# A change to a kernel

A Trainium2 kernel in raw Bass. Each change is traced through the code before it is run; then its result is given, and at the end why.

## The inputs

From the reference program:

~~~python
D_MODEL = 1024
BATCH = 1
SEQ = 256
DEPTH = 2
N_MIXERS = 2
N_SELF_HEADS = 12
N_MEM_HEADS = 4
HEAD_DIM = 64
SELF_WIDTH = N_SELF_HEADS * HEAD_DIM
MEM_WIDTH = N_MEM_HEADS * HEAD_DIM
MIX_WIDTH = SELF_WIDTH + MEM_WIDTH
N_MEM = 256
D_FF = -(-8 * D_MODEL // (3 * 256)) * 256
FOX_Q_BLOCK = 128
MOBA_BLOCK = 256
MOBA_TOPK = 3
MOBA_Q_CHUNK = 32
N_FOX_LAYERS = (DEPTH + 1) // 2
N_MOBA_LAYERS = DEPTH // 2
FOX_PROJ = 3 * SELF_WIDTH + N_SELF_HEADS + MEM_WIDTH
MOBA_PROJ = 3 * SELF_WIDTH + MEM_WIDTH
NEG = -1e30
RMS_EPS = 1e-6
DEPTH_2 = 1
CHUNK = 64
Q_BLOCK = 128
EPS = 1e-6
MLA_HEADS = 8
QK_NOPE = 64
QK_ROPE = 32
QK_HEAD = QK_NOPE + QK_ROPE
V_HEAD = 64
Q_LORA = 256
KV_LORA = 128
ROPE_THETA = 10000.0
LRU_WIDTH = 1024
LRU_BLOCKS = 8
LRU_BW = LRU_WIDTH // LRU_BLOCKS
CONV_WIDTH = 4
LRU_C = 8.0
PEER_HEADS = 8
N_KEYS = 128
N_EXPERTS = N_KEYS * N_KEYS
PEER_DKEY = 256
PEER_HALF = PEER_DKEY // 2
PEER_TOPK = 16
TOKEN_BLOCK = 128
_drawn_inputs = setup_inputs
def setup_inputs(seed=0):
    out = dict(first_inputs(seed))
    for name, value in second_inputs(seed + 1).items():
        if name != "x":
            out[name + "_2"] = value
    return out
def setup_inputs(seed=0):
    import zlib
    import numpy as np
    out = dict(_drawn_inputs(seed))
    spreads = {}
    factors = {'norm_mix': 3.374,
     'norm_mem': 8.0,
     'b_ada_2': 2.693,
     'norm1_g_2': 8.0,
     'q_a_norm_g_2': 8.0,
     'kv_a_norm_g_2': 8.0,
     'q_norm_g_2': 8.0,
     'k_norm_g_2': 8.0,
     'conv_b_2': 5.206,
     'b_rg_2': 30.474,
     'b_ig_2': 21.498,
     'norm2_g_2': 44.634}
    for name, (base, spread) in spreads.items():
        noise = np.random.default_rng([zlib.crc32(name.encode()), seed]).standard_normal(out[name].shape)
        drawn = base * np.exp(spread * noise) if base else spread * noise
        out[name] = __import__('jax').numpy.asarray(drawn.astype(out[name].dtype))
    for name, factor in factors.items():
        out[name] = (out[name] * factor).astype(out[name].dtype)
    return out
~~~

## The kernel

This version passes the check below. Parts that the changes do not touch are left out, as marked.

~~~python
from contextlib import ExitStack
import numpy as np
import concourse.bass as bass
from concourse import mybir
P = 128
T = 256
NB = T // P
D = 1024
KC = D // P
FF = 2816
NF = FF // P
HEADS = 12
# ... lines 13 to 38 left out
AXX = mybir.AxisListType.X
LAYER_TILES = [21, 20]
PAIRS = 4
# ... lines 42 to 57 left out
def stream_order():
    order = []
    for layer in range(2):
        at, gate = LAYER_AT[layer], 1 - layer
# ... lines 62 to 65 left out
    order += list(range(LAT_AT, WA_AT))
# ... lines 67 to 74 left out
def second_banks():
    names = [("lat", 0), ("lat", 1), ("lat", 2)] + [("lx", c) for c in range(KC)]
# ... lines 77 to 85 left out
    steps, at = [], 0
# ... lines 87 to 95 left out
LAT_AT = sum(LAYER_TILES) + 2 * PAIRS + 2 * (KC + 3 * NF)
LX_AT = LAT_AT + 3
# ... lines 98 to 129 left out
def two_blocks(nc, wstream, x_t, mem_t, cols, const, head_gains, c_rows, positions, w_krope, w_uq, w_ukv,
               w_rg, w_ig, sub_keys, w_ada, expert_u, expert_v, out):
    with ExitStack() as ctx:
# ... lines 133 to 137 left out
        def sem(name):
            return ctx.enter_context(nc.semaphore(name))
        ring = sb("ring", [P, RING * D])
        X = sb("X", [P, KC, T])
# ... lines 142 to 148 left out
        SQ = sb("SQ", [P, KC, T])
# ... lines 150 to 154 left out
        XGH = xg_split[:, 4096:4096 + KC * (T + 2)].rearrange("p (c t) -> p c t", c=KC)
        XGL = attn_split[:, 0]
# ... lines 157 to 159 left out
        V = attn[:, 6144:8192].rearrange("p (b e) -> p b e", b=NB)
# ... lines 161 to 187 left out
        XU = soft[:, 0:KC * 2 * (P + 1)].rearrange("p (c b t) -> p c b t", c=KC, b=NB)
# ... lines 189 to 196 left out
        pos_i = sb("pos_i", [P, NB], I32)
# ... lines 198 to 203 left out
        key_split, = beneath("key_split", [P, 1, 2 * D])
# ... lines 205 to 221 left out
        two_sums = sb("two_sums", [P, KC, 2])
        roots = sb("roots", [P, 6, NB])
        gsf = sb("gsf", [P, 8])
        lat_shift = sb("lat_shift", [P, 6])
        query_shift = sb("query_shift", [P, 6])
        KR = sb("KR", [P, NB, 2, ROPE])
# ... lines 228 to 231 left out
        S = mid[:, 0:4096]
# ... lines 233 to 236 left out
        XNAT = ring[:, 0:2048].rearrange("p (b d) -> p b d", b=NB)
# ... lines 238 to 242 left out
        tk = SQ[:, :, :].rearrange("p c t -> p (c t)")
# ... lines 244 to 264 left out
        PS = ctx.enter_context(nc.psum_tensor("PS", [P, 8, 512], F32))
        H2N = [PS[:, 4 + 2 * b:6 + 2 * b, :].rearrange("p a e -> p (a e)") for b in range(NB)]
        unit_landed = [sem(f"unit_landed{s}") for s in range(RING)]
        units_begun = sem("units_begun")
        hi_ready = sem("hi_ready")
        split_begun = sem("split_begun")
        mh_ready, ml_ready = sem("mh_ready"), sem("ml_ready")
        xh_ready, xl_ready = sem("xh_ready"), sem("xl_ready")
# ... lines 273 to 280 left out
        x_updated = sem("x_updated")
        tile_for = {"act": sem("tile_for_act"), "vec": sem("tile_for_vec"), "res": sem("tile_for_residual"),
                    "std": sem("sum_for_std")}
        took = {"act": sem("act_took"), "vec": sem("vec_took"), "res": x_updated, "std": sem("std_ready")}
        residual_squared, summed = sem("residual_squared"), sem("summed")
        squared, normed, mem_normed = sem("squared"), sem("normed"), sem("mem_normed")
        vec_step, act_step = sem("vec_step"), sem("act_step")
        fgate_logs, fcum_ready = sem("fgate_logs"), sem("fcum_ready")
        scores_ready, masked, rowmax = sem("scores_ready"), sem("masked"), sem("rowmax")
        exp_done, p_ready, pt_ready, pt_copied = sem("exp_done"), sem("p_ready"), sem("pt_ready"), sem("pt_copied")
        pv_done, heads_ready, heads_lo = sem("pv_done"), sem("heads_ready"), sem("heads_lo")
        down_part = sem("down_part")
        sums_set, pair_sums, root, mean_ready, diag_set, spread, rs_copied = (
            sem("sums_set"), sem("pair_sums"), sem("root"), sem("mean_ready"), sem("diag_set"), sem("spread"), sem("rs_copied"))
        rope_hi, rope_lo = sem("rope_hi"), sem("rope_lo")
        rech_ready, recl_ready, yh_ready, yl_ready = sem("rech_ready"), sem("recl_ready"), sem("yh_ready"), sem("yl_ready")
        keys_loaded, scaled = sem("keys_loaded"), sem("scaled")
        gained, shift_set = sem("gained"), sem("shift_set")
        query_made, query_scaled = sem("query_made"), sem("query_scaled")
        krope_set, qk_squared = sem("krope_set"), sem("qk_squared")
        gate_scaled, up_scaled = sem("gate_scaled"), sem("up_scaled")
        gate_ready, up_ready, silu_done, ff_ready, down_done = (
            sem("gate_ready"), sem("up_ready"), sem("silu_done"), sem("ff_ready"), sem("down_done"))
# ... lines 304 to 309 stand in the diff
        conv_ready, decay_ready, one_m_ready, root_ready, rec_ready = (
            sem("conv_ready"), sem("decay_ready"), sem("one_m_ready"), sem("root_ready"), sem("rec_ready"))
        y_ready, g2diag = sem("y_ready"), sem("g2diag")
        idx_ready, best_ready, gexp_ready, prob_ready, dot_ready, gelu_ready, w_ready = (
            sem("idx_ready"), sem("best_ready"), sem("gexp_ready"), sem("prob_ready"), sem("dot_ready"), sem("gelu_ready"),
            sem("w_ready"))
        topk_step = sem("topk_step")
        query_landed = [sem(f"query_landed{k}") for k in range(SIDE // 2)]
        u_landed = [sem(f"u_landed{k}") for k in range(SLOTS_U)]
        v_landed = [sem(f"v_landed{k}") for k in range(SLOTS_V)]
        h2_ready = sem("h2_ready")
        diag_ready, row_used = sem("diag_ready"), sem("row_used")
        half_summed = sem("half_summed")
        result_ready, stored = sem("result_ready"), sem("stored")
        def counts():
            awaited, made = {}, {}
            def due(s, k=1):
                awaited[s.name] = awaited.get(s.name, 0) + k
                return awaited[s.name]
            def one(s, k=1):
                made[s.name] = made.get(s.name, 0) + k
                return 1
            def own(s):
                return made[s.name]
# ... lines 334 to 336 left out
        def split_of(u):
# ... lines 338 to 341 left out
            return late_split if u < LAT_AT else key_split if u < WA_AT else wide_splits
# ... lines 343 to 348 left out
        groups = [[(pair, b) for pair in PAIR_ORDER for b in range(NB)]] * 2
        groups.append([(pair, b) for pair in range(4) for b in range(NB)])
# ... lines 351 to 373 left out
        def _(sp):
# ... lines 375 to 402 left out
            for u in range(LAT_AT, SPLIT_UNITS + 16 - SIDE):
# ... lines 404 to 408 left out
                if u == WO2_AT + RING:
                    sp.wait_ge(split_begun, WL_AT + 1)
                    load_side(0)
                if u == SPLIT_UNITS + RING - 1:
                    sp.wait_ge(split_begun, WO2_AT + 1)
# ... lines 414 to 423 left out
        def _(gp):
# ... lines 425 to 437 left out
            gp.wait_ge(split_begun, WA_AT)
# ... lines 439 to 467 left out
        def _(pe):
# ... lines 469 to 472 left out
            def begin(bank):
                if bank in free:
                    pe.wait_ge(*free[bank])
# ... lines 476 to 485 left out
            def tile_T(bank, by, src, waits=None):
                begin(bank)
# ... lines 488 to 495 left out
            def split_T(out, u, i, xh, xl, hi_waits=None, lo_waits=None):
                pe.wait_ge(hi_ready, u + 1 if i is None else i * RING + (u + 1))
                for k in range(KC):
# ... lines 499 to 501 left out
                    if k == 0:
                        mm.then_inc(split_begun, 1)
# ... lines 504 to 511 left out
            def proj(bank, u, x, waits=(None, None)):
                begin(bank)
                mm = split_T(PS[:, bank, 0:T], u, None, x[0], x[1], *waits)
                mm.then_inc(tile_for["act"], handed(bank, "act"))
            def pair_half(bank, u, half, x):
                if half == 0:
                    begin(bank)
# ... lines 519 to 521 left out
                for b in range(NB):
                    for q in range(4):
                        k = 4 * half + q
                        whi, wlo = (w[:, q * T:(q + 1) * T] for w in (hi_of(u), lo_of(u)))
                        for x, w in ((xh, whi), (xh, wlo), (xl, whi)):
                            first = b == 0 and q == 0 and w is whi and x is xh
                            mm = pe.matmul(PS[:, bank, b * T:(b + 1) * T], x[:, k, b * P:(b + 1) * P], w,
                                           start=first and half == 0, stop=(k == KC - 1 and x is xl), skip_group_check=True)
                            if first:
                                mm.then_inc(split_begun, 1)
                if half:
                    mm.then_inc(tile_for["act"], handed(bank, "act"))
            def norm_sum(bank, src, chunks, k=None, units=ones[:, 0:P]):
                begin(bank)
                for c in range(chunks):
                    if k is None:
                        pe.wait_ge(squared, due(squared))
                    mm = pe.matmul(PS[:, bank, 0:T], units, src[:, c, :], start=(c == 0), stop=(c == chunks - 1))
                mm.then_inc(tile_for["std"], handed(bank, "std"))
            def chunk_sum(bank):
                pe.wait_ge(summed, due(summed, KC - 1))
                begin(bank)
                pe.matmul(PS[:, bank, 0:T], ones[:, 0:P], SQ[:, 0, :], start=True, stop=True).then_inc(
# ... lines 545 to 548 left out
            def transpose_tile(bank, by, parts):
                begin(bank)
# ... lines 551 to 607 left out
            def out_part(bank, u, chunks, first=False, last=False, signal=False):
                pe.wait_ge(hi_ready, u + 1)
                for w, heads in ((hi_of(u), HH), (lo_of(u), HH), (hi_of(u), HL)):
                    if first is False:
                        pe.wait_ge(units_begun, u + 1)
                    for k in chunks:
                        mm = pe.matmul(PS[:, bank, 0:T], w[:, k * P:(k + 1) * P], heads[:, k, :],
                                       start=first, stop=last and heads is HL and k == chunks[-1], skip_group_check=True)
                        if signal:
                            mm.then_inc(split_begun, 1)
# ... lines 618 to 620 left out
            def first_block(layer):
# ... lines 622 to 627 left out
                if layer:
                    norm_sum(NORM_BANK, SQ, KC)
# ... lines 630 to 634 left out
                fresh = (xh_ready, xl_ready)
# ... lines 636 to 641 left out
                for s, (kind, c, _) in enumerate(FUSED[:-KC]):
# ... lines 643 to 656 left out
                    if layer == 0 and (kind, c) == ("v", 0):
                        pe.wait_ge(fcum_ready, due(fcum_ready))
                        begin(FQ_BANK)
                        for b in range(NB):
# ... lines 661 to 665 left out
                for c in range(HELD):
                    u, s = out_at + c, len(FUSED) - KC + c
                    begin(bank["wo", c])
# ... lines 669 to 678 left out
                begin(bank["wo", HELD])
# ... lines 680 to 684 left out
                for c in range(HELD + 1, KC):
                    u = out_at + c
                    begin(bank["wo", c])
                    mm = out_part(bank["wo", c], u, PAIR_ORDER, first=True, last=True, signal=True)
                    mm.then_inc(tile_for["res"], handed(bank["wo", c], "res"))
            def feed_forward(layer):
                base = NF * layer
                def early_gate_up(f, par, u):
                    for which, done in enumerate((gate_ready, up_ready)):
                        bank = ff_bank(layer, which, par)
                        begin(bank)
                        ready = (xh_ready, xl_ready) if f == 0 and which == 0 else (None, None)
# ... lines 697 to 700 left out
                def gate_up(f, par, u, i, fresh=False):
                    for which, (s, done) in enumerate(((silu_done, gate_ready), (ff_ready, up_ready))):
                        pe.wait_ge(s, f + (base - 1))
                        ready = (xh_ready, xl_ready) if fresh and which == 0 else (None, None)
                        mm = split_T(PS[:, ff_bank(layer, which, par), 0:T], u + which, i, FXH, FXL, *ready)
                        mm.then_inc(done, 1)
                def down(f, par, u, i, first=False, last=False):
# ... lines 708 to 711 left out
                    for o in range(KC):
                        out_o = PS[:, 4 + o // 2, (o % 2) * T:(o % 2 + 1) * T]
                        whi, wlo = (w[:, o * P:(o + 1) * P] for w in (hi_of(u), lo_of(u)))
                        mm = pe.matmul(out_o, whi, FH[:, par, :], start=first and o % 2 == 0, stop=False,
                                       skip_group_check=True)
                        if o == 0:
                            mm.then_inc(split_begun, 1)
                        pe.matmul(out_o, wlo, FH[:, par, :], start=False, stop=False, skip_group_check=True)
                        mm = pe.matmul(out_o, whi, FL[:, par, :], start=False, stop=last, skip_group_check=True)
# ... lines 721 to 734 left out
                with pe.Fori(0, (NF - 4) // 2) as i:
                    for m in range(2):
                        gate_up(i * 2 + (m + 4), m, u + 3 * m, i)
                        down(i * 2 + (m + 3), 1 - m, u + 3 * m + 2, i)
                u += 6 * ((NF - 4) // 2)
                down(NF - 1, (NF - 1) % 2, u, None, last=True)
                unit[0] = u + 1
                for bank in range(4):
                    free[bank] = (ff_ready, base + NF)
                made["res"] += KC
            pe.wait_ge(blank_set, 1)
            def start_busy(times):
                for _ in range(times):
                    pe.matmul(PS[:, 6, 0:P], blank[:], blank[:], start=True, stop=True)
            start_busy(STARTING)
            pe.wait_ge(units_set, 1)
            norm_sum(0, SQ, KC, units=start_units)
            start_busy(2)
            norm_sum(3, XN, KC, units=start_units)
            start_busy(4)
            for layer in range(2):
# ... lines 756 to 805 stand in the diff
            x2 = (X2H, X2L)
            for c in range(KC):
                proj(bank["lx", c], LX_AT + c, x2, (xh_ready, xl_ready) if c == 0 else (None, None))
                if c == 0:
                    pe.wait_ge(rope_hi, 1)
                    pe.wait_ge(rope_lo, 1)
                for b in range(NB):
                    at = 2 * b * ROPE
                    pe.matmul(PS[:, ROPE_BANK, at:at + 2 * ROPE].rearrange("p (s e) -> p s e", s=2),
                              X2H[:, c, b * P:(b + 1) * P], WKR[:, :, c, :],
                              start=b == 0 and c == 0, stop=False, skip_group_check=True)
                    mm = pe.matmul(PS[:, ROPE_BANK, at:at + ROPE], X2L[:, c, b * P:(b + 1) * P], WKRH[:, c, :],
                                   start=False, stop=c == KC - 1, skip_group_check=True)
                if c == KC - 1:
                    mm.then_inc(tile_for["act"], handed(ROPE_BANK, "act"))
                if c == 3:
                    pe.wait_ge(squared, due(squared, 3))
                    norm_sum(4, SQ, 2, k=0)
                    norm_sum(5, SQ[:, 2:3, :], 1, k=0)
            pe.wait_ge(lora_normed, due(lora_normed, 3))
            pe.wait_ge(latent_loaded, 16 * 4)
            for b in range(NB):
                for g in range(2):
                    at = bank["uq", 2 * b + g]
                    begin(at)
# ... lines 831 to 834 left out
            for b in range(NB):
                for g in range(2):
                    at = bank["ukv", 2 * b + g]
                    begin(at)
# ... lines 839 to 843 left out
            for c in range(KC):
                at = bank["lru", c]
                pe.wait_ge(conv_ready, due(conv_ready))
                begin(at)
# ... lines 848 to 864 left out
            for j in range(4):
                u = WA_AT + j
                for o in range(2):
                    at = bank["wa", 2 * j + o]
                    begin(at)
# ... lines 870 to 872 left out
                    for q, (w, low) in enumerate(((hi_of(u), 0), (lo_of(u), 0), (hi_of(u), 4))):
                        for k in range(4):
                            mm = pe.matmul(PS[:, at, 0:T], w[:, (4 * o + k) * P:(4 * o + k + 1) * P], MEMH[:, low + k, :],
                                           start=q == 0 and k == 0, stop=q == 2 and k == 3)
                            if o == 0 and q == 0 and k == 0:
                                mm.then_inc(split_begun, 1)
                    mm.then_inc(tile_for["vec"], handed(at, "vec"))
            for c in range(KC):
                at, u = bank["wl", c], WL_AT + c
                begin(at)
                mm = split_T(PS[:, at, 0:T], u, None, RECH, RECL, *((rech_ready, recl_ready) if c == 0 else (None, None)))
                mm.then_inc(tile_for["vec"], handed(at, "vec"))
            for c in range(KC):
                at, u = bank["wo", c], WO2_AT + c
                begin(at)
# ... lines 888 to 891 left out
            def key_scores(h, bank, blocks=range(NB)):
                begin(bank)
# ... lines 894 to 899 left out
            def query(j):
                at = 2 + j % 2
                begin(at)
# ... lines 903 to 912 left out
            def early_query(j, b):
                at = early_bank(j, b)
                begin(at)
# ... lines 916 to 928 left out
            def natural_h2(b):
                for g in range(2):
                    begin(4 + 2 * b + g)
# ... lines 932 to 935 left out
            def weigh(i):
# ... lines 937 to 940 left out
                for g in range(2):
                    if n % 8 == 0 and k == 0:
                        begin(2 * b + g)
                    mm = pe.matmul(PS[:, 2 * b + g, :], DIAG[:, i % 8, :], VB[i % SLOTS_V][:, g * 512:(g + 1) * 512],
                                   start=n % 8 == 0 and k == 0, stop=n % 8 == 7 and k == EXPK - 1, skip_group_check=True)
# ... lines 946 to 971 left out
            def weigh_rows(first, last):
                with pe.Fori(0, (last - first) // SLOTS_V) as turn:
                    for m in range(SLOTS_V):
                        pe.wait_ge(v_landed[m], turn * 16 + 16 * (first // SLOTS_V + 1))
                        pe.wait_ge(diag_ready, turn * SLOTS_V + (first + m + 1))
                        for g in range(2):
                            mm = pe.matmul(PS[:, 2 * (first // (8 * EXPK)) + g, :], DIAG[:, m, :],
                                           VB[m][:, g * 512:(g + 1) * 512], start=False, stop=False, skip_group_check=True)
# ... lines 980 to 993 left out
            for k in range(EXPK):
                weigh(8 * EXPK + k)
                if k in NATURAL_AT:
# ... lines 997 to 999 left out
                    transpose_tile(4 + q % 2, "act",
                                   [(X[:, 4 * (q % 2) + c, (q // 2) * P:(q // 2 + 1) * P], P, P) for c in range(4)])
                if k in GATE_AT:
                    g = GATE_AT.index(k)
                    pe.wait_ge(g2diag, KC)
                    begin(4 + g)
# ... lines 1006 to 1011 left out
        def _(act):
# ... lines 1013 to 1015 left out
            act.dma_start(X[:], x_t).then_inc(x_loaded, 16)
            act.wait_ge(blank_set, 1)
            def squares(src, chunks=KC, updated=None, dst=SQ):
                for c in range(chunks):
                    if updated is not None:
                        act.wait_ge(updated, due(updated))
                    act.activation(dst[:, c, :], src[:, c, :], ACT.Square).then_inc(squared, 1)
# ... lines 1023 to 1027 left out
            def split_hi(u, i=None):
                if u >= SPLIT_UNITS:
                    return
                v = 16 * (u // RING + 1)
                act.wait_ge(unit_landed[u % RING], v if i is None else i * 16 + v)
                if u >= SPLITS and not fills_wait(u):
                    act.wait_ge(split_begun, u - 1 if i is None else i * RING + (u - 1))
                act.activation(hi_of(u), raw(u), ACT.Copy).then_inc(hi_ready, 1)
            def chunks_hi(dst, src, s, done, chunks=range(KC)):
                for c in chunks:
# ... lines 1038 to 1075 left out
            def first_block(layer):
# ... lines 1077 to 1079 left out
                def value_tile(kind, c):
                    return PS[:, bank[kind, c], :].rearrange("p (b e) -> p b e", b=NB)
                split_hi(at + 2)
# ... lines 1083 to 1086 left out
                split_hi(at + 3)
                if layer == 0:
                    chunks_hi(XH, XN, normed, xh_ready)
                take(KT[:, 7, :], tile("km", 1))
                split_hi(at + 4)
                if layer:
                    chunks_hi(XH, XN, normed, xh_ready)
                take(V[:, :, 768:D], value_tile("vm", 1))
                split_hi(at + 5)
                if layer == 0:
                    split_hi(at + 6)
                    take(FY[:], tile("gate", 0), ACT.Identity, bias=colv("b_f"))
                before, earlier, earliest = None, None, None
                for s, (kind, c, _) in enumerate(FUSED[:-KC]):
# ... lines 1101 to 1106 left out
                    split_hi(FUSED_AT[layer] + s + 2)
# ... lines 1108 to 1119 left out
                for c in range(HELD):
# ... lines 1121 to 1125 left out
                    if c == 0:
                        split_hi(out_at + 2)
                    before, earlier, earliest = group_at[len(FUSED) - KC + c], before, earlier
                group_heads(layer, earliest)
                split_hi(out_at + HELD)
# ... lines 1131 to 1133 left out
                for c in range(KC):
                    if c < KC - 2:
                        split_hi(out_at + HELD + 1 + c)
                    act.wait_ge(x_updated, due(x_updated))
                    act.activation(XH[:, c, :], X[:, c, :], ACT.Copy, scale=colv(f"norm_ffn{layer}", c)).then_inc(xh_ready, 1)
                    act.activation(SQ[:, c, :], X[:, c, :], ACT.Square).then_inc(residual_squared, 1)
                split_hi(LAYER_AT[layer] + PROJ_UNITS[layer] + 2)
                std(7, D)
            def feed_forward(layer):
# ... lines 1143 to 1159 left out
                split_hi(u + 3)
                early_silu(0)
                chunks_hi(FXH, XN, normed, xh_ready, range(0, 2))
                split_hi(u + 4)
# ... lines 1164 to 1167 left out
                chunks_hi(FXH, XN, normed, xh_ready, range(2, KC))
                split_hi(u + 5)
                early_silu(1)
                split_hi(u + 6)
                split_hi(u + 7)
                product_hi(1, 1, False)
                u += 8
                with act.Fori(0, (NF - 4) // 2) as i:
                    for m in range(2):
                        silu(i * 2 + (m + 2), m)
                        split_hi(u + 3 * m, i)
                        product_hi(i * 2 + (m + 2), m, True)
                        split_hi(u + 3 * m + 1, i)
                        split_hi(u + 3 * m + 2, i)
                u += 3 * (NF - 4)
                for f in (NF - 2, NF - 1):
                    silu(f, f % 2)
                    split_hi(u)
# ... lines 1186 to 1188 left out
                    product_hi(f, f % 2, True)
                    split_hi(u + 1)
                    split_hi(u + 2)
                    u += 3
            act.activation(spare[:, 0:1], blank[:, 0:1], ACT.Sqrt)
            act.wait_ge(mem_landed, 16)
            squares(MEM)
            std(0, D, RM)
            act.wait_ge(x_loaded, 16)
            squares(X, dst=XN)
            split_hi(0)
            std(3, D)
            chunks_hi(MEMH, MN, mem_normed, mh_ready)
            split_hi(1)
            act.wait_ge(cols_loaded, 16)
            for layer in range(2):
                if layer:
                    squares(X, updated=x_updated)
                first_block(layer)
                feed_forward(layer)
            bank = banks[2]
            act.wait_ge(gsf_set, 1)
# ... lines 1211 to 1222 stand in the diff
            act.wait_ge(spread, 1)
            act.activation(RM[:], PS[:, 4, 0:T], ACT.Copy).then_inc(rs_copied, 1)
            for c in range(KC):
                act.wait_ge(normed, due(normed))
                act.activation(X2H[:, c, :], XN[:, c, :], ACT.Identity, bias=mod[:, c:c + 1]).then_inc(xh_ready, 1)
            split_hi(LAT_AT + 4)
            act.wait_ge(spread, 2)
            act.activation(RS[:], PS[:, 5, 0:T], ACT.Copy).then_inc(rs_copied, 1)
            for c in range(3):
                act.wait_ge(lat_scaled, c + 1)
                act.activation(HT[:, c, :], HT[:, c, :], ACT.Identity, bias=lat_shift[:, c:c + 1]).then_inc(
                    took["act"], one(took["act"]))
            act.wait_ge(took["act"], own(took["act"]))
            squares(HT, chunks=3)
            for c in range(KC):
                split_hi(LX_AT + c + 2)
                act.wait_ge(tile_for["act"], due(tile_for["act"]))
                act.activation(XC[:, c, :], PS[:, bank["lx", c], 0:T], ACT.Identity, scale=colv("conv_w", 24 + c),
                               bias=colv("conv_b", c))
                act.activation(LX[:, c, 3:3 + T], PS[:, bank["lx", c], 0:T], ACT.Copy).then_inc(took["act"], one(took["act"]))
                if c == 1:
                    act.wait_ge(angle_ready, due(angle_ready))
# ... lines 1245 to 1250 left out
            take(KR[:, :, :, :], PS[:, ROPE_BANK, 0:2 * NB * ROPE].rearrange("p (b s e) -> p b s e", b=NB, s=2))
            for b in range(NB):
                for g in range(2):
                    take(QKN[:, b, g * 384:(g + 1) * 384], PS[:, bank["uq", 2 * b + g], 0:384])
            for b in range(NB):
# ... lines 1256 to 1263 left out
            act.activation(soft[:, 0:768], QKN[:, 0, :], ACT.Square).then_inc(qk_squared, 1)
            for c in range(KC):
                split_hi(GATE2_AT + c + 2)
                take(LG[:, c, :], PS[:, bank["gate", c], 0:T], ACT.Gelu_apprx_tanh)
                if c < 3:
                    if c:
                        act.wait_ge(krope_set, c)
                    act.activation(soft[:, (c + 1) * 768:(c + 2) * 768], QKN[:, c + 1, :], ACT.Square).then_inc(qk_squared, 1)
# ... lines 1272 to 1276 left out
            for c in range(KC):
                act.wait_ge(tile_for["act"], due(tile_for["act"]))
                act.activation(SQ[:, c, :], PS[:, bank["lru", c], 0:T], ACT.Sigmoid, bias=colv("b_rg", c))
# ... lines 1280 to 1283 left out
            def decays(chunks):
                for c in chunks:
                    act.activation(TH[:, c, :], SQ[:, c, :], ACT.Tanh, scale=spl[:, 2, c:c + 1])
                    act.activation(SQ[:, c, :], SQ[:, c, :], ACT.Exp,
                                   scale=spl[:, 3, c:c + 1]).then_inc(decay_ready, one(decay_ready))
            before, earlier, earliest = None, None, None
            for c in range(16):
# ... lines 1291 to 1298 left out
                split_hi(MERGE_AT + c + 2)
# ... lines 1300 to 1314 left out
            for j in range(4):
                split_hi(WA_AT + j + 2)
            for c in range(KC):
                split_hi(WL_AT + c + 2)
# ... lines 1319 to 1321 left out
            split_hi(WO2_AT + 2)
            for c in range(KC):
                if c < KC - 1:
                    split_hi(WO2_AT + c + 3)
                act.wait_ge(x_updated, due(x_updated))
                act.activation(SQ[:, c, :], X[:, c, :], ACT.Square).then_inc(residual_squared, 1)
                act.activation(XU[:, c, :, 0:P], X[:, c, :].rearrange("p (b t) -> p b t", b=NB), ACT.Copy,
# ... lines 1329 to 1394 left out
        def _(ve):
# ... lines 1396 to 1401 left out
            def add_square(c):
                ve.wait_ge(residual_squared, due(residual_squared))
                if c:
                    if c > 1:
                        ve.wait_ge(summed, own(summed))
                    ve.tensor_tensor(SQ[:, 0, :], SQ[:, 0, :], SQ[:, c, :], ALU.add).then_inc(summed, one(summed))
            def scale_norm(dst, src, gain, rs, done, chunks=range(KC)):
                for c in chunks:
                    ve.scalar_tensor_tensor(dst[:, c, :], src[:, c, :], gain[:, c:c + 1], rs[:],
                                                     ALU.mult, ALU.mult).then_inc(done, one(done))
            def split_lo(u, i=None):
                if u >= SPLIT_UNITS:
                    return
                ve.wait_ge(hi_ready, u + 1 if i is None else i * RING + (u + 1))
                ve.tensor_tensor(lo_of(u), raw(u), hi_of(u).bitcast(F32), ALU.subtract).then_inc(units_begun, 1)
            def chunks_lo(dst, src, hi, ready, done, chunks=range(KC)):
                for c in chunks:
                    ve.wait_ge(ready, due(ready))
                    ve.tensor_tensor(dst[:, c, :], src[:, c, :], hi[:, c, :].bitcast(F32),
                                     ALU.subtract).then_inc(done, one(done))
# ... lines 1422 to 1458 left out
            def group_low(layer, g):
                pair, b = groups[layer][g]
                ve.wait_ge(heads_ready, group_base[layer] + g + 1)
                ve.tensor_tensor(low_heads(layer, pair)[:, b * P:(b + 1) * P], PS[:, 7, 0:P],
                                 HH[:, pair, b * P:(b + 1) * P].bitcast(F32), ALU.subtract).then_inc(heads_lo, 1)
            def first_block(layer):
                at, bank = LAYER_AT[layer], banks[layer]
                if layer:
                    split_lo(at + 2)
                    invert_rms()
                    scale_norm(XN, X, gain("norm_mix1"), RS, normed)
                    split_lo(at + 3)
                chunks_lo(XL, XN, XH, xh_ready, xl_ready)
# ... lines 1472 to 1476 left out
                for s, (kind, c, _) in enumerate(FUSED[:-KC]):
# ... lines 1478 to 1484 left out
                    if layer == 0 and s == 1:
                        ve.wait_ge(const_loaded, 16)
                        ve.wait_ge(fgate_logs, due(fgate_logs))
                        ve.scalar_tensor_tensor(FY[:], FY[:], 0.0, FG[:], ALU.min, ALU.subtract).then_inc(vec_step, one(vec_step))
# ... lines 1489 to 1530 left out
                def gained_lo(c):
                    ve.wait_ge(xh_ready, due(xh_ready))
                    ve.scalar_tensor_tensor(XL[:, c, :], X[:, c, :], colv(f"norm_ffn{layer}", c), XH[:, c, :].bitcast(F32),
                                            ALU.mult, ALU.subtract).then_inc(xl_ready, one(xl_ready))
                for c in range(KC):
                    ve.wait_ge(tile_for["res"], due(tile_for["res"]))
                    ve.tensor_tensor(X[:, c, :], X[:, c, :], PS[:, bank["wo", c], 0:T], ALU.add).then_inc(x_updated, one(x_updated))
                    if c:
                        gained_lo(c - 1)
# ... lines 1540 to 1542 left out
                gained_lo(KC - 1)
# ... lines 1544 to 1552 left out
            def modulation():
# ... lines 1554 to 1560 left out
                ve.tensor_tensor(gsf[:], gs1[:], gain("norm_final"), ALU.mult).then_inc(gsf_set, 1)
            def feed_forward(layer):
# ... lines 1563 to 1579 left out
                def product_lo(f, par, waits):
# ... lines 1581 to 1583 left out
                    ve.tensor_tensor(FL[:, par, :], FA[:, par, :], FH[:, par, :].bitcast(F32),
                                     ALU.subtract).then_inc(fl_ready, 1)
# ... lines 1586 to 1594 left out
                scale_norm(XN, X, gain(f"norm_ffn{layer}"), RS, normed, range(0, 2))
# ... lines 1596 to 1599 left out
                scale_norm(XN, X, gain(f"norm_ffn{layer}"), RS, normed, range(2, KC))
                scale_gate(1)
                split_lo(u + 5)
                chunks_lo(FXL, XN, FXH, xh_ready, xl_ready)
# ... lines 1604 to 1620 left out
                else:
# ... lines 1622 to 1626 left out
                                        i * 3 + (ADA_FF0 + a), a)
                            split_lo(u + 3 * m + 2, i)
                    one(vec_step, 48 - ADA_FF0)
                    ve.wait_ge(rope_hi, 1)
                    ve.tensor_tensor(WKRL, wkr[:, :, :], WKRH.bitcast(F32), ALU.subtract).then_inc(rope_lo, 1)
                    ve.memset(two_sums[:, :, 0], 1.0)
                    ve.tensor_tensor(two_sums[:, :, 1], gain("norm_final"), gain("norm_final"), ALU.mult).then_inc(sums_set, 1)
                    with ve.Fori((48 - ADA_FF0) // ADA_SLOTS, loops) as i:
                        for m in range(2):
                            looped(u, i, m)
                            split_lo(u + 3 * m + 2, i)
                u += 3 * (NF - 4)
                if layer:
                    modulation()
                for f in (NF - 2, NF - 1):
                    split_lo(u)
                    product(f, f % 2)
                    product_lo(f, f % 2, True)
                    split_lo(u + 1)
                    if f == NF - 2:
                        split_lo(u + 2)
                    if layer == 0:
# ... lines 1649 to 1660 stand in the diff
                    ve.tensor_tensor(XGH[:, :, T + 1], mod[:, 0:8], XGH[:, :, T].bitcast(F32), ALU.subtract).then_inc(shift2_set, 1)
                    ve.wait_ge(gsf_set, 1)
                for c in range(KC):
                    if c < KC - 2:
                        ve.wait_ge(down_part, (KC // 2 - 1) * layer + c // 2 + 1)
                    else:
# ... lines 1667 to 1677 stand in the diff
                    ve.tensor_copy(hs8[:, 0, 0:NB], pos_i[:, :]).then_inc(vec_step, one(vec_step))
                    ve.wait_ge(vec_step, own(vec_step))
                shift = float(np.float32(np.pi / 2)) if q else 0.0
                ve.tensor_scalar(ang[:, b, q * 16:q * 16 + 16], freq, hs8[:, 0, b:b + 1], None, ALU.mult).then_inc(vec_step, one(vec_step))
                ve.wait_ge(vec_step, own(vec_step))
                ve.tensor_scalar(ang[:, 6 + b, q * 16:q * 16 + 16], ang[:, b, q * 16:q * 16 + 16],
                                      float(np.float32(1 / (2 * np.pi))), 0.25 * q, ALU.mult, ALU.add).then_inc(vec_step, one(vec_step))
                ve.wait_ge(vec_step, own(vec_step))
                for v in (12582912.0, -12582912.0):
                    ve.tensor_scalar(ang[:, 6 + b, q * 16:q * 16 + 16], ang[:, 6 + b, q * 16:q * 16 + 16],
                                          v, None, ALU.add).then_inc(vec_step, one(vec_step))
                    ve.wait_ge(vec_step, own(vec_step))
                src = ang[:, b, q * 16:q * 16 + 16]
                turns = ang[:, 6 + b, q * 16:q * 16 + 16]
                two_pi = 2 * np.pi
                p1 = 6.28125
                p2 = float(np.float32(round((two_pi - p1) * 2 ** 21) / 2 ** 21))
                p3 = float(np.float32(two_pi - p1 - p2))
                for part in (p1, p2, p3):
                    dst = ang[:, 2 + b, q * 16:q * 16 + 16]
                    ve.scalar_tensor_tensor(dst, turns, -part, src, ALU.mult, ALU.add).then_inc(vec_step, one(vec_step))
                    ve.wait_ge(vec_step, own(vec_step))
# ... lines 1700 to 1705 left out
                if b == NB - 1 and q:
# ... lines 1707 to 1710 left out
            def conv(chunks):
                for c in chunks:
# ... lines 1713 to 1725 left out
            def head_scale(s):
# ... lines 1727 to 1744 left out
                for dst, u, v in ((w[0], t1, cos), (w[1], t2, sin), (w[2], t1, sin), (w[3], t2, cos)):
                    ve.tensor_tensor(dst, u, v, ALU.mult).then_inc(vec_step, one(vec_step))
                    if dst is w[3]:
                        ve.wait_ge(vec_step, own(vec_step))
                ve.wait_ge(vec_step, own(vec_step))
                ve.tensor_tensor(t1, w[0], w[1], ALU.subtract).then_inc(vec_step, one(vec_step))
                ve.tensor_tensor(t2, w[2], w[3], ALU.add).then_inc(qk_normed, one(qk_normed))
                ve.wait_ge(qk_normed, own(qk_normed))
            ve.memset(blank[:], 0.0).then_inc(blank_set, 1)
            ve.memset(start_units, 1.0).then_inc(units_set, 1)
            ve.wait_ge(cols_loaded, 16)
            invert_rms(RM)
            scale_norm(MN, MEM, gain("norm_mem0"), RM, mem_normed)
            invert_rms()
            split_lo(0)
            chunks_lo(MEML, MN, MEMH, mh_ready, ml_ready)
            split_lo(1)
            split_lo(2)
            scale_norm(XN, X, gain("norm_mix0"), RS, normed)
            split_lo(3)
            for layer in range(2):
# ... lines 1766 to 1771 stand in the diff
            ve.tensor_tensor(roots[:, 2, :], roots[:, 1, :], roots[:, 1, :], ALU.mult).then_inc(vec_step, one(vec_step))
# ... lines 1773 to 1778 stand in the diff
            ve.tensor_tensor(roots[:, 5, :], roots[:, 4, :], roots[:, 1, :], ALU.mult).then_inc(vec_step, one(vec_step))
            ve.wait_ge(vec_step, own(vec_step))
            for q, r in ((0, 5), (1, 1)):
                for b in range(NB):
                    ins = ve.tensor_scalar(DG[:, q * T + b * P:q * T + (b + 1) * P], ident, roots[:, r, b:b + 1], None, ALU.mult)
                ins.then_inc(diag_set, 1)
            def scale_latent(c):
                at = bank["lat", c]
                ve.wait_ge(lat_made, c + 1)
                ve.tensor_copy(lat_shift[:, 3 + c:4 + c], PS[:, at, T:T + 1]).then_inc(vec_step, one(vec_step))
# ... lines 1789 to 1794 stand in the diff
                ve.scalar_tensor_tensor(XN[:, c, :], X[:, c, :], gsf[:, c:c + 1], RM[:],
                                        ALU.mult, ALU.mult).then_inc(normed, one(normed))
            scale_latent(0)
            split_lo(LAT_AT + 3)
            for c in range(KC):
                ve.wait_ge(xh_ready, due(xh_ready))
                ve.scalar_tensor_tensor(X2L[:, c, :], XN[:, c, :], mod[:, c:c + 1], X2H[:, c, :].bitcast(F32),
                                        ALU.add, ALU.subtract).then_inc(xl_ready, one(xl_ready))
                if c == 2:
                    scale_latent(1)
            scale_latent(2)
            split_lo(LAT_AT + 4)
            ve.wait_ge(rs_copied, 2)
            for c in range(KC):
                ve.scalar_tensor_tensor(X[:, c, :], X[:, c, :], col[:, COLS["norm_final"] + c:COLS["norm_final"] + c + 1], RS[:],
                                        ALU.mult, ALU.mult).then_inc(vec_step, one(vec_step))
                if c == 3:
                    split_lo(LX_AT + 2)
            for c in range(KC):
                ve.memset(LX[:, c, 0:3], 0.0).then_inc(vec_step, one(vec_step))
            ve.wait_ge(vec_step, own(vec_step))
# ... lines 1816 to 1828 left out
            for c in range(KC):
                split_lo(GATE2_AT + c + 2)
                if c == 0:
                    ve.wait_ge(took["act"], LATENT_TAKEN)
                    for b in range(NB):
# ... lines 1834 to 1849 left out
            def recurrence_lo(chunks):
                for q in chunks:
                    ve.wait_ge(rech_ready, due(rech_ready))
                    ve.tensor_tensor(RECL[:, q, :], XC[:, q, :], RECH[:, q, :].bitcast(F32), ALU.subtract).then_inc(recl_ready, 1)
            before, earlier, earliest = None, None, None
            for c in range(16):
# ... lines 1856 to 1867 left out
                if 1 <= c <= 4:
# ... lines 1869 to 1872 left out
                    ve.tensor_tensor(XC[:, q, :], SQ[:, q, :], SQ[:, q, :], ALU.mult).then_inc(vec_step, one(vec_step))
# ... lines 1874 to 1878 left out
                if c >= 8:
# ... lines 1880 to 1882 left out
                    ve.tensor_tensor_scan(TH[:, q, :], SQ[:, q, :], MEM[:, q, :], 0.0, ALU.mult, ALU.add).then_inc(vec_step, one(vec_step))
# ... lines 1884 to 1898 left out
            for c in range(KC):
# ... lines 1900 to 1906 left out
                ve.tensor_tensor(YL[:, c, :], Y[:, c, :], YH[:, c, :].bitcast(F32), ALU.subtract).then_inc(yl_ready, 1)
            for c in range(KC):
                split_lo(WO2_AT + c + 2)
                ve.wait_ge(tile_for["res"], due(tile_for["res"]))
                ve.scalar_tensor_tensor(X[:, c, :], PS[:, bank["wo", c], 0:T], mod[:, 16 + c:17 + c], X[:, c, :],
                                                 ALU.mult, ALU.add).then_inc(x_updated, one(x_updated))
# ... lines 1913 to 1928 left out
            def scale_queries(pair):
                for j in pair:
                    src = PS[:, early_bank(j, 0), 0:2 * P + 2].rearrange("p (b t) -> p b t", b=NB)
                    ve.wait_ge(query_made, j + 3)
                    ve.tensor_copy(query_shift[:, j:j + 1], src[:, 0, P:P + 1])
                    ve.tensor_tensor(QQ[j].rearrange("p (b t) -> p b t", b=NB), src[:, :, 0:P],
                                     RS[:].rearrange("p (b t) -> p b t", b=NB), ALU.mult).then_inc(query_scaled, 1)
            def scale_chunk(c):
                ve.scalar_tensor_tensor(XN[:, c, :], X[:, c, :], gs2[:, c:c + 1], RS[:], ALU.mult, ALU.mult).then_inc(scaled, 1)
# ... lines 1938 to 2112 left out
    for layer in range(2):
# ... lines 2114 to 2159 left out
def kernel(**inputs):
# ... lines 2161 to 2168 left out
    arrays = {
# ... lines 2170 to 2176 left out
        "positions": n["positions_2"][0].reshape(NB, P).T,
# ... lines 2178 to 2190 left out
    args.append(nc.dram_tensor("out", (NB, P, D), F32, kind="ExternalOutput").ap())
# ... lines 2192 to 2194 left out
~~~

## The check

Each version is built for the chip and then run in the instruction-level simulator with its race detector on. The run must end, and the outputs must be finite and agree with the reference within bounds. A version can fail by a data race, a semaphore race, a deadlock, NaN or inf, wrong values, a read of memory that it has not written, or a refusal by the build. The simulator fills memory that was never written with NaN and refuses most reads of bytes that still belong to an earlier tile. The race detector takes semaphore waits and drains, with what follows from them, as order. Queue order serves between TensorE's matmuls and transposes, except in the row-tile case below; on another engine it does not order a compute instruction's write after an earlier compute instruction's read, whatever the distance. It also counts as data races, when nothing orders them, two engines on one PSUM bank and 32-partition quadrant, reads included; two matmuls from different row tiles of one tiling mode into one bank and quadrant; and two Pool instructions in which different Q7 cores both read or both write the same 16 partitions, the cores being counted from each operand's start partition. A wait on an engine's compute instruction covers its earlier compute instructions. Most reads of SBUF or PSUM bytes last written under another tensor's name are refused, padding included.

## Change 1, to the kernel above

~~~diff
--- before.py
+++ after.py
@@ -304,6 +304,7 @@
         c_ready, angle_ready, trig_ready = sem("c_ready"), sem("angle_ready"), sem("trig_ready")
         lora_normed = sem("lora_normed")
         gsf_set, shift2_set = sem("gsf_set"), sem("shift2_set")
+        odd_squared = sem("odd_squared")
         lat_made, lat_scaled = sem("lat_made"), sem("lat_scaled")
         hsq_ready, hstd_ready, qk_normed = sem("hsq_ready"), sem("hstd_ready"), sem("qk_normed")
         lam_ready, sp_exp, sp_ln, sp_ready = sem("lam_ready"), sem("sp_exp"), sem("sp_ln"), sem("sp_ready")
@@ -756,50 +757,55 @@
                 first_block(layer)
                 feed_forward(layer)
             bank = banks[2]
-            def pair_part(chunks):
-                for c in chunks:
-                    pe.wait_ge(squared, due(squared))
-                    for b in range(NB):
-                        mm = pe.matmul(PS[:, 3, 2 * b:2 * b + 2], SQ[:, c, b * P:(b + 1) * P], two_sums[:, c, :],
-                                       start=c == 0 and b == 0, stop=c == KC - 1, skip_group_check=True)
-                return mm
+            def pair_part(c):
+                s = odd_squared if c % 2 else squared
+                pe.wait_ge(s, due(s))
+                for b in range(NB):
+                    mm = pe.matmul(PS[:, 3, 2 * b:2 * b + 2], SQ[:, c, b * P:(b + 1) * P], two_sums[:, c, :],
+                                   start=c == 0 and b == 0, stop=c == KC - 1, skip_group_check=True)
+                if c == KC - 1:
+                    mm.then_inc(pair_sums, 1)
             def spread_row(a):
                 pe.wait_ge(diag_set, a + 1)
                 pe.matmul(PS[:, 4 + a, 0:T], ones[:, 0:P], DG[:, a * T:(a + 1) * T], start=True, stop=True).then_inc(spread, 1)
-            def latent(c):
+            def latent_coarse(c):
                 at, u = bank["lat", c], LAT_AT + c
                 begin(at)
                 pe.wait_ge(hi_ready, u + 1)
-                if c == 0:
-                    pe.wait_ge(shift2_set, 1)
                 for k in range(KC):
                     if c == 0:
                         pe.wait_ge(xh_ready, due(xh_ready))
                     mm = pe.matmul(PS[:, at, 0:T + 2], hi_of(u)[:, k * P:(k + 1) * P], XGH[:, k, :], start=k == 0, stop=False,
                                    skip_group_check=True)
-                    if k == 0:
+                    if k == 0 and c != 1:
                         mm.then_inc(split_begun, 1)
-                if c == 0:
-                    begin(3)
-                    pe.wait_ge(sums_set, 1)
-                    pair_part(range(0, 4))
+                    if c == 0:
+                        pair_part(k)
                 pe.wait_ge(units_begun, u + 1)
                 for k in range(KC):
                     pe.matmul(PS[:, at, 0:T + 2], lo_of(u)[:, k * P:(k + 1) * P], XGH[:, k, :], start=False, stop=k == KC - 1,
                               skip_group_check=True)
-                if c == 0:
-                    pair_part(range(4, KC)).then_inc(pair_sums, 1)
+            def latent_fine(c):
+                at, u = bank["lat", c], LAT_AT + c
                 for k in range(KC):
                     if c == 0:
                         pe.wait_ge(xl_ready, due(xl_ready))
                     mm = pe.matmul(PS[:, at, 0:T], hi_of(u)[:, k * P:(k + 1) * P], XGL[:, k, :], start=False, stop=k == KC - 1,
                                    skip_group_check=True)
+                    if k == 0 and c == 1:
+                        mm.then_inc(split_begun, 1)
                 mm.then_inc(lat_made, handed(at, "act"))
-            latent(0)
-            latent(1)
+            begin(3)
+            pe.wait_ge(sums_set, 1)
+            pe.wait_ge(shift2_set, 1)
+            latent_coarse(0)
+            latent_coarse(1)
+            latent_fine(0)
             spread_row(0)
-            latent(2)
+            latent_fine(1)
             spread_row(1)
+            latent_coarse(2)
+            latent_fine(2)
             free[3] = (diag_set, 2)
             free[4] = (rs_copied, 1)
             free[5] = (rs_copied, 2)
@@ -1211,12 +1217,13 @@
             for c in range(KC):
                 act.wait_ge(x_updated, due(x_updated))
                 act.activation(XGH[:, c, 0:T], X[:, c, :], ACT.Copy, scale=gsf[:, c:c + 1]).then_inc(xh_ready, 1)
-                act.activation(SQ[:, c, :], X[:, c, :], ACT.Square).then_inc(squared, 1)
+                if c % 2 == 0:
+                    act.activation(SQ[:, c, :], X[:, c, :], ACT.Square).then_inc(squared, 1)
             early_table(ACT.Sqrt)
-            split_hi(LAT_AT + 2)
             act.wait_ge(pair_sums, 1)
             act.activation(roots[:, 0, :], PS[:, 3, 0:2 * NB].rearrange("p (b j) -> p b j", b=NB)[:, :, 0], ACT.Sqrt,
                            bias=EPS, scale=1.0 / D).then_inc(root, 1)
+            split_hi(LAT_AT + 2)
             act.wait_ge(mean_ready, 1)
             act.activation(roots[:, 3, :], roots[:, 2, :], ACT.Sqrt, bias=EPS, scale=1.0 / D).then_inc(root, 1)
             split_hi(LAT_AT + 3)
@@ -1649,12 +1656,7 @@
                         half = KC // 2 * (f % 2)
                         chunks_lo(MEML, MN, MEMH, mh_ready, ml_ready, range(half, half + KC // 2))
                     u += 3
-                if layer == 0:
-                    split_lo(u - 1)
-                def gained_lo(c):
-                    ve.wait_ge(xh_ready, due(xh_ready))
-                    ve.scalar_tensor_tensor(XGL[:, c, :], X[:, c, :], gsf[:, c:c + 1], XGH[:, c, 0:T].bitcast(F32),
-                                            ALU.mult, ALU.subtract).then_inc(xl_ready, one(xl_ready))
+                split_lo(u - 1)
                 if layer:
                     ve.tensor_copy(XGH[:, :, T], mod[:, 0:8]).then_inc(vec_step, one(vec_step))
                     ve.wait_ge(vec_step, own(vec_step))
@@ -1667,11 +1669,9 @@
                         ve.wait_ge(down_done, base + NF)
                     ve.tensor_tensor(X[:, c, :], X[:, c, :], PS[:, 4 + c // 2, (c % 2) * T:(c % 2 + 1) * T],
                                               ALU.add).then_inc(x_updated, one(x_updated))
-                    if layer and c:
-                        gained_lo(c - 1)
-                if layer:
-                    gained_lo(KC - 1)
-                    split_lo(u - 1)
+                    if layer and c % 2:
+                        ve.wait_ge(x_updated, own(x_updated))
+                        ve.tensor_tensor(SQ[:, c, :], X[:, c, :], X[:, c, :], ALU.mult).then_inc(odd_squared, 1)
                 ve.wait_ge(x_updated, own(x_updated))
             def trig(b, q):
                 if b == 0 and q == 0:
@@ -1766,6 +1766,12 @@
                 first_block(layer)
                 feed_forward(layer)
             bank = banks[2]
+            def gained_lo(c):
+                ve.wait_ge(xh_ready, due(xh_ready))
+                ve.scalar_tensor_tensor(XGL[:, c, :], X[:, c, :], gsf[:, c:c + 1], XGH[:, c, 0:T].bitcast(F32),
+                                        ALU.mult, ALU.subtract).then_inc(xl_ready, one(xl_ready))
+            for c in range(4):
+                gained_lo(c)
             ve.wait_ge(root, 1)
             ve.reciprocal(roots[:, 1, :], roots[:, 0, :]).then_inc(vec_step, one(vec_step))
             ve.wait_ge(vec_step, own(vec_step))
@@ -1773,6 +1779,8 @@
             ve.wait_ge(vec_step, own(vec_step))
             ve.tensor_tensor(roots[:, 2, :], roots[:, 2, :], PS[:, 3, 0:2 * NB].rearrange("p (b j) -> p b j", b=NB)[:, :, 1],
                              ALU.mult).then_inc(mean_ready, 1)
+            for c in range(4, 6):
+                gained_lo(c)
             ve.wait_ge(root, 2)
             ve.reciprocal(roots[:, 4, :], roots[:, 3, :]).then_inc(vec_step, one(vec_step))
             ve.wait_ge(vec_step, own(vec_step))
@@ -1789,6 +1797,8 @@
                 ve.tensor_tensor(HT[:, c, :], PS[:, at, 0:T], RM[:], ALU.mult).then_inc(vec_step, one(vec_step))
                 ve.wait_ge(vec_step, own(vec_step) - 1)
                 ve.tensor_tensor(lat_shift[:, c:c + 1], lat_shift[:, 3 + c:4 + c], PS[:, at, T + 1:T + 2], ALU.add).then_inc(lat_scaled, 1)
+            for c in range(6, KC):
+                gained_lo(c)
             split_lo(LAT_AT + 2)
             ve.wait_ge(rs_copied, 1)
             for c in range(KC):
~~~

### Trace

1. The diff, in order.
- Hunk 1 adds semaphore `odd_squared`.
- Hunk 2 (PE): `pair_part` takes one chunk. `latent` is split into `latent_coarse` and `latent_fine`, which are reordered. The `split_begun` increment for c=1 moves to the fine part. The waits on `sums_set` and `shift2_set`, and `begin(3)`, go first.
- Hunk 3 (ACT): only even chunks of SQ are squared, and `split_hi(LAT_AT + 2)` moves behind the first root.
- Hunk 4 (VE, end of `feed_forward`): `split_lo(u - 1)` goes before the X updates in both layers, and `gained_lo` leaves.
- Hunk 5 (VE): odd SQ chunks become X*X.
- Hunks 6 to 8 (VE): `gained_lo` returns for chunks 0-3, 4-5 and 6-7 around the root work.

2. Hunk 1: the name is created by the same `sem` helper. Only VE increments it and only PE waits on it, so no second engine can meet the wait. The growth is one semaphore.

3. Hunk 2, counts of `squared`. ACT makes 4 increments (c = 0, 2, 4, 6) where it made 8. PE takes `s = odd_squared if c % 2 else squared`, so `due(squared)` advances by 4 and `due(odd_squared)` reaches 4. The later `pe.wait_ge(squared, due(squared, 3))` stays aligned with `squares(HT, chunks=3)`. For c=7, PE waits for odd_squared 4, which VE gives with its last square. The counts match.

4. Bank 3: c=0, b=0 has start. It clears the bits of the bank, b=1 writes other columns whose bits are then clear, and later chunks accumulate. The interleaved coarse matmuls go to `bank["lat", 0]`. The old code had that bank open when it called `begin(3)`, and `begin` there would have waited on itself had they been one bank. `pair_sums` fires on c=7, b=1, the last matmul. ACT reads after it, and VE reads after `root` 1, so ACT's read is over. No two engines meet in bank 3.

5. Accumulation in the lat banks. Coarse(0) starts on T+2 columns, adds lo, and then coarse(1) opens before fine(0). Could both sit in one bank? The old latent(1) would then have waited for a take of lat 0 that needed `spread` 1, issued after latent(1), so the passing code implies separate banks. By the Trainium skill's PSUM page, `first_mm` clears only its own bank's bits, so fine(0) with start=False adds to lat 0. `lat_made` now sits on fine(c) in order 0, 1, 2, and PE matmuls complete in order, so it covers the shift columns too.

6. `split_begun` and slot reuse. `split_hi(u)` waits for `u - 1`, which means unit u-2 has begun and u-3 is over.
- LAT_AT+2 needs LAT_AT+1: the first coarse(0) matmul, and LAT_AT-1 is past.
- LAT_AT+3 needs LAT_AT+2: now the first matmul of fine(1). Does unit LAT_AT still have a reader then? Its hi is last read by fine(0) and its lo by coarse(0), both before fine(1) on PE.
- LAT_AT+4 needs LAT_AT+3: the first of coarse(2), after all of fine(1), the last reader of LAT_AT+1.

Had c=1 signalled in coarse(1), fine(0) would have been exposed; the condition `c != 1` prevents that. There are three increments as before.

7. Deadlock, walked by hand.
- PE coarse(0) needs xh_ready chunk by chunk, squared, odd_squared, and units_begun for LAT_AT. All come from X updates and earlier splits.
- Pair_sums then lets ACT make root 1.
- ACT goes on to `split_hi(LAT_AT + 2)`, satisfied by coarse(0).
- VE has made gained_lo 0-3, takes root 1, makes mean_ready and gained_lo 4-5.
- ACT makes root 2 and stops at `split_hi(LAT_AT + 3)` for fine(1).
- VE takes root 2, makes diag_set 1 and 2, then gained_lo 6-7, so xl_ready gets its eighth.
- PE passes fine(0), spread_row(0), fine(1), spread_row(1); ACT is released and copies RM.
- Coarse(2) needs `units_begun` LAT_AT+3 from `split_lo(LAT_AT + 2)`, whose hi is already made.
- VE waits for rs_copied 1, scales XN, then scale_latent(0) finds lat_made 1.

No cycle appears. Calls of `gained_lo` number 8 and precede the X2L waits, so the xh_ready targets keep their order.

8. Hunk 3: does ACT's later write of SQ[:, 1] in `squares(HT, chunks=3)` race with VE's odd write or PE's read? ACT has waited on pair_sums, behind which PE waited on odd_squared and finished its reads. Closed by `act.wait_ge(pair_sums, 1)`.

9. Hunk 4: `split_lo(u - 1)` for layer 1 is unit LAT_AT+1, since units u and u+1 of the last trip are LAT_AT-1 and LAT_AT. It waits for hi_ready LAT_AT+2. ACT's `split_hi(u + 2)` needs split_begun LAT_AT, the first matmul of down(NF-1). That down needs the products and the lo of LAT_AT-1, both earlier on VE, so VE can wait here before its X updates. The lo slot was last read by LAT_AT-2, which is finished by that signal. The units_begun order is unchanged. What the slot lies beneath is left out; the hi half of the slot was already written at this point.

10. Hunk 5: VE reads X[:, c] just written; `ve.wait_ge(x_updated, own(x_updated))` orders it. The Trainium skill warns that the drain alone does not make a same-engine read after write safe, and the wait is there. SQ[:, c] was earlier read by VE in `add_square`, and written by ACT under residual_squared, which VE awaited. The x_updated wait also covers VE's earlier instructions. PE's `chunk_sum` read of SQ[:, 0] is not touched by odd chunks. Both inputs are the same SBUF slice, start quadrant equal, and fp32 output to SBUF is legal. A VE-written SQ already feeds the ones matmul in `chunk_sum`.

11. Hunks 6 to 8: gained_lo reads X, gsf and XGH, writes XGL. Later VE writes of X (the norm_final scaling) follow `rs_copied` 2, hence spread_row(1), hence fine(0) after xl_ready 8, so the reads are done. XGL is written before fine(0) for all chunks; fine(1) and fine(2) follow on PE. Could X2H, X2L or XN overwrite XGH or XGL while coarse(2) and fine(2) still read? The old latent(2) also ran after spread_row(0), with no wait holding those writes back, so a shared region would have raced already. The same argument covers DG and HT. `shift2_set` is awaited before coarse(0) reads columns T and T+1.

12. Nothing fails in the printed lines. The riskiest access is ACT's overwrite of unit LAT_AT's hi slot, closed by the c=1 `split_begun` increment on fine(1). The residual doubt is the earlier lo write of LAT_AT+1 over a region whose layout is left out. The forecast is a pass.

Verdict before the run: it passes the check (chance of passing: 85 in 100).

### Result

The version passed the check.

## Why change 1 passed

A near version failed with a data race:

~~~text
RaceCondition: Single-core race (core 0)
WRITE(key_split) without proper synchronization with prior op READ(key_split) which is PE instruction #5120, but this WRITE is only synchronized with PE instructions through #5104.
Prior Instruction I-6189 :  PE Matmult wait:S[xl_ready]>=49 out=[dt.float32@PS_set:[[4096, 128], [1, 256]]] in=[dt.float32r@attn_split_set:[[8192, 128], [1, 256]], dt.float32r@key_split_set:[[2048, 128], [1, 128]]] start_tensor_calc=False stop_tensor_calc=False tile_size=(128, 128) tile_position=(0, 0) 
[cut]
~~~

From that version to this one:

~~~diff
--- before.py
+++ after.py
@@ -778,5 +778,5 @@
                     mm = pe.matmul(PS[:, at, 0:T + 2], hi_of(u)[:, k * P:(k + 1) * P], XGH[:, k, :], start=k == 0, stop=False,
                                    skip_group_check=True)
-                    if k == 0:
+                    if k == 0 and c != 1:
                         mm.then_inc(split_begun, 1)
                     if c == 0:
@@ -793,4 +793,6 @@
                     mm = pe.matmul(PS[:, at, 0:T], hi_of(u)[:, k * P:(k + 1) * P], XGL[:, k, :], start=False, stop=k == KC - 1,
                                    skip_group_check=True)
+                    if k == 0 and c == 1:
+                        mm.then_inc(split_begun, 1)
                 mm.then_inc(lat_made, handed(at, "act"))
             begin(3)
~~~

The change moves the last reads of unit `LAT_AT`'s hi half from before the next unit's coarse pass to after it. PE now issues `latent_coarse(1)` ahead of `latent_fine(0)`. ACT's `split_hi(u)` overwrites a slot after `act.wait_ge(split_begun, u - 1 ...)`. For `LAT_AT + 3` that wait is met by the increment belonging to unit `LAT_AT + 1`, that is, the c=1 signal. Counting: c=0 brings `split_begun` to `LAT_AT + 1`, c=1 to `LAT_AT + 2`, which is the value `split_hi(LAT_AT + 3)` awaits.

With `if k == 0 and c != 1:` in the coarse part and `if k == 0 and c == 1:` in the fine part, the c=1 signal follows all of `latent_fine(0)`, the last reader of unit `LAT_AT`'s hi half.

The near version signals from the first matmul of `latent_coarse(1)`, before `latent_fine(0)`. Its message names a matmul that waits on `xl_ready`, reads `attn_split_set` (where `XGL` lies) and `key_split_set`, with both start and stop false: a matmul of `latent_fine(0)`, since only c=0 waits on `xl_ready`. The unordered WRITE to `key_split` is likely ACT's `split_hi(LAT_AT + 3)`; the message does not print the writer.

The trace in hindsight. The forecast was right. Step 6 decided it: it counted `split_begun`, saw that fine(0) reads the old hi half late, and named `c != 1` as the guard; the near version's message confirms that. One reason in step 4 is false: `begin(3)` would not have waited on itself had lat 0 been in bank 3, since the old code called `handed` for lat 0 only at the end of `latent(0)`. The banks differ for another reason: the start of `pair_part` would have cleared lat 0's bits between its hi and lo passes, so the lo pass would have overwritten the hi sums. Steps 5, 9 and 11 rest partly on left-out lines: the lat banks and shared regions were inferred from the former order, and the layout under the slot of unit `LAT_AT+1` was left open. The passed run settles these doubts for the simulator only: distinct lat banks, the early `split_lo(u - 1)`, and XGL, XGH and X2 overlap. On a chip they are not run.

To carry over. When part of a unit's work is moved behind the next unit's, check that the signal releasing its buffer still comes after its last read; a signal on the first matmul of the next unit covers only what the engine issued before it.
